# A change to a kernel

A Trainium2 kernel in raw Bass. Each change is traced through the code before it is run; then its result is given, and at the end why.

## The inputs

From the reference program:

~~~python
D_MODEL = 1024
BATCH = 1
SEQ = 256
DEPTH = 2
DIFF_HEADS = 4
DIFF_HEAD_DIM = 64
DIFF_V_DIM = 2 * DIFF_HEAD_DIM
DIFF_WIDTH = DIFF_HEADS * DIFF_V_DIM
WIN_HEADS = 8
WIN_KV_HEADS = 2
WIN_GROUP = WIN_HEADS // WIN_KV_HEADS
WIN_HEAD_DIM = 64
WIN_WIDTH = WIN_HEADS * WIN_HEAD_DIM
WINDOW = 128
BLOCK = 128
REL_BUCKETS = 32
REL_MAX_DIST = 128
TOTAL_HEADS = DIFF_HEADS + WIN_HEADS
C_DQ = DIFF_HEADS * 2 * DIFF_HEAD_DIM
C_DK = DIFF_HEADS * 2 * DIFF_HEAD_DIM
C_DV = DIFF_WIDTH
C_WQ = WIN_WIDTH
C_WK = WIN_KV_HEADS * WIN_HEAD_DIM
C_WV = WIN_KV_HEADS * WIN_HEAD_DIM
C_GATE = 2 * D_MODEL
IN_COLS = C_DQ + C_DK + C_DV + C_WQ + C_WK + C_WV + C_GATE
IN_SPLITS = (C_DQ, C_DQ + C_DK, C_DQ + C_DK + C_DV, C_DQ + C_DK + C_DV + C_WQ,
             C_DQ + C_DK + C_DV + C_WQ + C_WK, C_DQ + C_DK + C_DV + C_WQ + C_WK + C_WV)
N_GROUPS = 4
EXPERTS_PER_GROUP = 8
N_EXPERTS = N_GROUPS * EXPERTS_PER_GROUP
TOP_K = 2
EXPERT_HIDDEN = 512
MOE_BLOCK = 128
RMS_EPS = 1e-6
def setup_inputs(seed: int = 0) -> dict:
    key = jax.random.key(seed)
    ks = jax.random.split(key, 20)
    def nrm(k, shape, s):
        return jax.random.normal(k, shape, jnp.float32) * s
    L, D, F, E = DEPTH, D_MODEL, EXPERT_HIDDEN, N_EXPERTS
    return {
        'x': nrm(ks[0], (BATCH, SEQ, D), 1.0),
        'w_in': nrm(ks[1], (L, D, IN_COLS), D ** -0.5),
        'diff_lambda': nrm(ks[2], (L, 4, DIFF_HEAD_DIM), 0.1),
        'diff_subln': 1.0 + nrm(ks[3], (L, DIFF_V_DIM), 0.02),
        'win_sink': nrm(ks[4], (L, WIN_HEADS), 0.5),
        'w_branch_diff': nrm(ks[5], (L, DIFF_WIDTH, D), DIFF_WIDTH ** -0.5),
        'w_branch_win': nrm(ks[6], (L, WIN_WIDTH, D), WIN_WIDTH ** -0.5),
        'w_out': nrm(ks[7], (L, D, D), D ** -0.5),
        'rel_bias': nrm(ks[8], (REL_BUCKETS, TOTAL_HEADS), 0.5),
        'norm_mix': 1.0 + nrm(ks[9], (L, D), 0.02),
        'norm_ffn': 1.0 + nrm(ks[10], (L, D), 0.02),
        'w_router_group': nrm(ks[11], (L, D, N_GROUPS), D ** -0.5),
        'b_router_group': nrm(ks[12], (L, N_GROUPS), 0.01),
        'w_router_expert': nrm(ks[13], (L, D, E), D ** -0.5),
        'b_router_expert': nrm(ks[14], (L, E), 0.01),
        'w_exp_gate': nrm(ks[15], (L, E, D, F), D ** -0.5),
        'w_exp_up': nrm(ks[16], (L, E, D, F), D ** -0.5),
        'w_exp_down': nrm(ks[17], (L, E, F, D), F ** -0.5),
        'norm_final': 1.0 + nrm(ks[18], (D,), 0.02),
    }
def setup_inputs(seed=0):
    import zlib
    import numpy as np
    out = dict(_drawn_inputs(seed))
    spreads = {}
    factors = {'win_sink': 8.0, 'b_router_group': 2.926, 'norm_final': 8.506, 'b_router_expert': 3.342}
    for name, (base, spread) in spreads.items():
        noise = np.random.default_rng([zlib.crc32(name.encode()), seed]).standard_normal(out[name].shape)
        drawn = base * np.exp(spread * noise) if base else spread * noise
        out[name] = __import__('jax').numpy.asarray(drawn.astype(out[name].dtype))
    for name, factor in factors.items():
        out[name] = (out[name] * factor).astype(out[name].dtype)
    return out
~~~

## The kernel

This version passes the check below. Parts that the changes do not touch are left out, as marked.

~~~python
import math
from contextlib import ExitStack
import concourse.bass as bass
import numpy as np
from concourse import mybir
F32 = mybir.dt.float32
I32 = mybir.dt.int32
U32 = mybir.dt.uint32
ALU = mybir.AluOpType
ACT = mybir.ActivationFunctionType
AX = mybir.AxisListType
P = 128
DEPTH, S, D = 2, 256, 1024
TT = S // P
KD = D // P
DH, WH, KVH, HD = 4, 8, 2, 64
DW = DH * 2 * HD
WINDOW, BUCKETS = 128, 32
HEADS = DH + WH
GROUPS, PER_GROUP = 4, 8
E = GROUPS * PER_GROUP
F = 512
KF = F // P
SCALE = HD ** -0.5
EPS = 1e-6
NEG = -1e30
C_DQ, C_DK, C_DV, C_WQ = 0, DW, 2 * DW, 3 * DW
C_WKV = 4 * DW
C_GATE = C_WKV + 2 * KVH * HD
IN_COLS = C_GATE + 2 * D
REL = 2 * S - 1
SPAN = 3 * P
RING = 6
UNITS_MIX = 12
QUAD = 4
QUADS = E // QUAD
TURNS_MIX = UNITS_MIX // RING
TURNS_QUAD = 3 * QUAD // RING
TURNS_FIRST = 1
LATE_TURNS = 2
TURNS_LAYER = TURNS_MIX + TURNS_FIRST + TURNS_QUAD * (QUADS - 1)
UNIT = KD * 512
SLOTS = 32
ROUNDS = S // SLOTS
ITEMS = DH + WH // 2
GATE_TILES = 2 * KD
RG = 8
RW = RG + E
X_LOADED = 3
QKV_OUT = 17
EARLY = 15
QKV_ACT = (QKV_OUT + 1) // 2
QKV_DVE = QKV_OUT // 2
ADDS_MIX = 2 * TT
ADDS_LAYER = ADDS_MIX + QUADS * 2 * TT
DVE_STEPS_MIX = 53
T_ID, T_TRI, T_ONES, T_IOTA = 0, P, 2 * P, 3 * P
T_GROUP = T_IOTA + S
T_LI = T_GROUP + E
T_OMLI = T_LI + DEPTH
T_W = T_OMLI + DEPTH
def lambda_init(layer):
    return 0.8 - 0.6 * math.exp(-0.3 * layer)
def shape_tables():
    t = np.zeros((P, T_W), np.float32)
    i = np.arange(P)
    t[i, T_ID + i] = 1.0
    t[:, T_TRI:T_TRI + P] = i[:, None] < i[None, :]
    t[:, T_ONES:T_ONES + P] = 1.0
    t[:, T_IOTA:T_IOTA + S] = 1 + np.arange(S)
    t[:, T_GROUP:T_GROUP + E] = 1 + np.arange(E) // PER_GROUP
    for layer in range(DEPTH):
        t[:, T_LI + layer] = lambda_init(layer)
        t[:, T_OMLI + layer] = 1.0 - lambda_init(layer)
    hot = np.zeros((BUCKETS + 1, REL), np.float32)
    half, exact = BUCKETS // 2, BUCKETS // 4
# ... lines 77 to 90 left out
def build(nc, A, out):
    ds = bass.ds
    with ExitStack() as ctx:
        def sb(name, shape, dt=F32):
            return ctx.enter_context(nc.sbuf_tensor(name, shape, dt))
        def pb(name, shape):
            return ctx.enter_context(nc.psum_tensor(name, shape, F32))
        def sem(name):
            return ctx.enter_context(nc.semaphore(name))
        ring = sb("ring", [P, RING, 8, 512])
        late = sb("late", [P, 2 * UNIT + HEADS * SPAN])
        tab = sb("tab", [P, T_W])
        gain_mix = sb("gain_mix", [P, D])
        gain_ffn = sb("gain_ffn", [P, D])
        sub_g = sb("sub_g", [P, DEPTH])
        sinks = sb("sinks", [P, DEPTH, WH])
        lam2 = sb("lam2", [P, DEPTH, 2])
        neg_lam = sb("neg_lam", [P, DEPTH])
        w_r = sb("w_r", [P, DEPTH, KD, RW])
        b_r = sb("b_r", [P, DEPTH, RW])
        relx = sb("relx", [BUCKETS + 1, HEADS])
        eps_c = sb("eps_c", [P, 1])
        warm = sb("warm", [P, 1])
        x = sb("x", [P, TT, D])
        h = sb("h", [P, TT, D])
        hT = sb("hT", [P, KD, S])
        ss = sb("ss", [P, TT])
        rs = sb("rs", [P, TT])
        kdup = sb("kdup", [P, KVH, S])
        wv = sb("wv", [P, TT, KVH * HD])
# ... lines 121 to 124 left out
        sinkexp = sb("sinkexp", [P, 2, 4])
        rec = sb("rec", [P, 2, 4])
        lg = sb("lg", [P, TT, RW])
        masked = sb("masked", [P, TT, E])
# ... lines 129 to 140 left out
        def view(name, tensor, start, shape, rows=P):
            pattern = "p " + " ".join("abcd"[:len(tensor.shape) - 1]) + " -> p (" + " ".join("abcd"[:len(tensor.shape) - 1]) + ")"
            flat = tensor[...].rearrange(pattern) if len(tensor.shape) > 2 else tensor[...]
            flat = flat[0:rows, start:start + math.prod(shape)]
            if len(shape) == 1:
                return flat
            names = "abcd"[:len(shape)]
            return flat.rearrange("p (" + " ".join(names) + ") -> p " + " ".join(names),
                                  **dict(zip(names, shape)))
# ... lines 150 to 163 left out
        junk = (view("junk_mix", hT, 0, (D,)), view("junk_ffn", gates, g2, (D,)))
        lamp = view("lamp", late, UNIT // 2 + DH * S, (DEPTH, 4, HD))
        xg = view("xg", gates, 0, (KD, P))
        ys = view("ys", gates, D, (D,))
# ... lines 168 to 177 left out
        o_wsel = view("o_wsel", gates, g2 + 1728, (TT, SLOTS))
        ident = tab[:, T_ID:T_ID + P]
        tri = tab[:, T_TRI:T_TRI + P]
        ones = tab[:, T_ONES:T_ONES + P]
        iota = tab[:, T_IOTA:T_IOTA + S]
        hot = gates[:, 0, :, :].rearrange("p a b -> p (a b)")[0:BUCKETS + 1, 0:REL]
        f_sb = gates[:, 0, :, :].rearrange("p a b -> p (a b)")[0:HEADS, 1024:1024 + REL]
# ... lines 185 to 188 left out
        scratch = nc.dram_tensor("bias_scratch", (HEADS, 2 * S), F32)
        bias_src_in = sem("bias_src_in")
        tab_in = sem("tab_in")
        const_in = sem("const_in")
        x_in = [sem(f"x_in{t}") for t in range(TT)]
        slot_in = [sem(f"slot_in{i}") for i in range(RING)]
        late_in = [sem(f"late_in_{n}") for n in ("gate", "up", "down")]
        gu_free = sem("gu_free")
        down_free = sem("down_free")
        norm_step = sem("norm_step")
        wkv_in = sem("wkv_in")
        gain_mix_in = sem("gain_mix_in")
        gain_ffn_in = sem("gain_ffn_in")
        gain_free = sem("gain_free")
        bias_row = sem("bias_row")
        bias_row_sb = sem("bias_row_sb")
        bias_out = sem("bias_out")
        bias_in = sem("bias_in")
        lam_sums = sem("lam_sums")
        lam_exp = sem("lam_exp")
        pre_step = sem("pre_step")
        eps_ready = sem("eps_ready")
        x_added = sem("x_added")
        squared = sem("squared")
        root_ready = sem("root_ready")
        h_ready = sem("h_ready")
        hT_psum = sem("hT_psum")
        hT_act = sem("hT_act")
        hT_dve = sem("hT_dve")
        proj_done = sem("proj_done")
        proj_act = sem("proj_act")
        proj_dve = sem("proj_dve")
        gates_ready = sem("gates_ready")
# ... lines 222 to 273 left out
        def fl(a, pair):
            return a[:, 2 * pair:2 * pair + 2, :].rearrange("p a b -> p (a b)")
        def kn(s):
            return ring[:, s, :, :]
        def kw(s):
            return ring[:, s, :, :].rearrange("p k n -> p (k n)").rearrange("p (k n) -> p k n", k=KF)
        BIAS_SRC, CONSTS = 3, 4
        block = ctx.enter_context(nc.Block())
        @block.sync
        def _(sp):
            for t in range(TT):
                sp.dma_start(x[:, t, :], A["x"].rearrange("b (t p) d -> p (b t) d", p=P)[:, t, :]).then_inc(x_in[t], 16)
            MIX_PROJ = QKV_OUT + GATE_TILES
            proj_last = [4, 8, 13, QKV_OUT] + [QKV_OUT + 4 * (i + 1) for i in range(4)]
            with sp.Fori(0, DEPTH) as l:
                def expert(index, where, i):
                    name = ("w_exp_gate", "w_exp_up", "w_exp_down")[i]
                    s = 3 * where + i
                    if where == 2:
                        dst, arrives = (late_down if i == 2 else late_gu[:, i, :, :]), late_in[i]
                    else:
                        dst, arrives = (kw(s) if i == 2 else kn(s)), slot_in[s]
                    order = "o (k p) n -> p (o k) n" if i == 2 else "o (p k) n -> p (o k) n"
                    return sp.dma_start(dst, A[name].rearrange("l e a b -> (l e) a b")[
                        ds(index, 1), :, :].rearrange(order, p=P)).then_inc(arrives, 16)
                sp.wait_ge(gain_free, l * 2 + 1)
                sp.dma_start(gain_mix[:, :], A["norm_mix"][ds(l, 1), :].broadcast_to((P, D))).then_inc(gain_mix_in, 16)
                sp.wait_ge(tab_in, 16)
                sp.wait_ge(bias_src_in, 16 * BIAS_SRC)
                cols = [C_DQ, C_DK, C_DV, C_WQ] + [C_GATE + 512 * i for i in range(4)]
                for u, c in enumerate(cols):
                    if u < RING:
                        sp.wait_ge(down_free if u % 3 == 2 else gu_free, l * E + (u // 3 + 1))
                        sp.sem_inc(sp_marks, 1)
                    else:
                        sp.wait_ge(proj_done, l * MIX_PROJ + proj_last[u - RING])
                    sp.dma_start(kn(u % RING), A["w_in"][ds(l, 1), :, c:c + 512].rearrange(
                        "o (k p) n -> p (o k) n", p=P)).then_inc(slot_in[u % RING], 16)
                    if u == 1:
                        sp.dma_start(wkv[:, :, :], A["w_in"][ds(l, 1), :, C_WKV:C_GATE].rearrange(
                            "o (k p) n -> p (o k) n", p=P)).then_inc(wkv_in, 16)
                    if u == 3:
                        sp.dma_start(gain_ffn[:, :], A["norm_ffn"][ds(l, 1), :].broadcast_to((P, D))).then_inc(gain_ffn_in, 16)
                for u, name in ((8, "w_branch_diff"), (9, "w_branch_win")):
                    sp.wait_ge(proj_done, l * MIX_PROJ + proj_last[u - RING])
                    sp.dma_start(kw(u % RING), A[name][ds(l, 1), :, :].rearrange(
                        "o (k p) n -> p (o k) n", p=P)).then_inc(slot_in[u % RING], 16)
                for u, c in ((10, 0), (11, 512)):
                    sp.wait_ge(proj_done, l * MIX_PROJ + proj_last[u - RING])
                    sp.dma_start(kn(u % RING), A["w_out"][ds(l, 1), :, c:c + 512].rearrange(
                        "o (k p) n -> p (o k) n", p=P)).then_inc(slot_in[u % RING], 16)
                sp.wait_ge(proj_done, l * MIX_PROJ + proj_last[6])
# ... lines 326 to 349 left out
                with sp.Fori(0, E // 2 - 3) as pair:
                    for odd in range(2):
# ... lines 352 to 358 left out
                        expert(index, odd, 2)
            sp.wait_ge(gain_free, DEPTH * 2 + 1)
            sp.dma_start(gain_mix[:, :], A["norm_final"].unsqueeze(0).broadcast_to((P, D))).then_inc(gain_mix_in, 16)
            out_v = out.rearrange("b (t p) d -> p (b t) d", p=P)
            for t in range(TT):
                sp.wait_ge(h_ready, DEPTH * (2 * TT) + t + 1)
                sp.dma_start(out_v[:, t, :], h[:, t, :]).then_inc(y_out, 16)
            sp.wait_ge(y_out, TT * 16)
        @block.gpsimd
        def _(pool):
            pool.memset(eps_c[:, :], EPS).then_inc(eps_ready, 1)
            pool.memset(w_r[:, :, :, GROUPS:RG], 0.0).then_inc(router_pad, 1)
            pool.memset(b_r[:, :, GROUPS:RG], NEG).then_inc(router_pad, 1)
            pool.dma_start(lamp[:, :, :, :],
                           A["diff_lambda"].unsqueeze(0).broadcast_to((P, DEPTH, 4, HD))).then_inc(const_in, 16)
            pool.dma_start(sub_g[:, :], A["diff_subln"].rearrange("l p -> p l"), allow_slow_non_contiguous=True).then_inc(const_in, 16)
            pool.dma_start(sinks[:, :, :], A["win_sink"].unsqueeze(0).broadcast_to((P, DEPTH, WH))).then_inc(const_in, 16)
            pool.dma_start(b_r[:, :, RG:RW],
                           A["b_router_expert"].unsqueeze(0).broadcast_to((P, DEPTH, E))).then_inc(const_in, 16)
            pool.wait_ge(bias_row_sb, 1)
            pool.dma_start(scratch.ap()[:, 0:REL], f_sb).then_inc(bias_out, 16)
            pool.wait_ge(bias_out, 16)
            spread = bass.AP(scratch, 0, [[1, P], [2 * S, HEADS], [1, SPAN]])
            pool.dma_start(bias_t[:, :, :], spread).then_inc(bias_in, 16)
            for l in range(DEPTH):
                pool.dma_start(w_r[:, l, :, 0:GROUPS],
                               A["w_router_group"][l].rearrange("(p k) n -> p k n", p=P)).then_inc(router_in, 16)
                pool.dma_start(w_r[:, l, :, RG:RW],
                               A["w_router_expert"][l].rearrange("(p k) n -> p k n", p=P)).then_inc(router_in, 16)
            pool.dma_start(b_r[:, :, 0:GROUPS],
                           A["b_router_group"].unsqueeze(0).broadcast_to((P, DEPTH, GROUPS))).then_inc(router_in, 16)
            for l in range(1, DEPTH):
                pool.wait_ge(proj_done, l * (QKV_OUT + GATE_TILES) + 1)
                pool.dma_start(bias_t[:, :, :], spread).then_inc(bias_in, 16)
        @block.tensor
        def _(pe):
            pe.wait_ge(bias_src_in, 16 * BIAS_SRC)
            pe.matmul(psA[0:HEADS, 0, 0:REL], relx[:, :], hot, start=True, stop=True).then_inc(bias_row, 1)
            pe.wait_ge(tab_in, 16)
            def transposes(l, norm, t):
                pe.wait_ge(h_ready, l * (2 * TT) + (norm * TT + t + 1))
                dst = psT if t == 0 else psO
                for b in range(2):
                    for k in range(4):
                        i = pe.transpose(dst[:, b, k * P:(k + 1) * P], h[:, t, (4 * b + k) * P:(4 * b + k + 1) * P], ident)
                    i.then_inc(hT_psum, 1)
            def hT_copied(l, norm, t):
                pe.wait_ge(hT_act, l * (2 * TT) + (norm * TT + t + 1))
                pe.wait_ge(hT_dve, l * (2 * TT) + (norm * TT + t + 1))
            def proj_bank_free(l, n):
                m = n - 2
                if m < 0:
                    return
                if m < QKV_OUT and m % 2:
                    pe.wait_ge(proj_dve, l * QKV_DVE + (m // 2 + 1))
                else:
                    done = m // 2 + 1 if m < QKV_OUT else QKV_ACT + m - QKV_OUT + 1
                    pe.wait_ge(proj_act, l * (QKV_ACT + GATE_TILES) + done)
            def slot_loaded(l, u):
                pe.wait_ge(slot_in[u % RING], l * (16 * TURNS_LAYER) + 16 * (u // RING + 1))
            def feature_tile(l, n, w):
                proj_bank_free(l, n)
                for k in range(KD):
                    i = pe.matmul(psA[:, n % 2, 0:S], w[:, k, :], hT[:, k, :], start=(k == 0), stop=(k == KD - 1))
                return i.then_inc(proj_done, 1)
            def token_tile(l, n, t, w, width):
                proj_bank_free(l, n)
                for k in range(KD):
                    i = pe.matmul(psA[:, n % 2, 0:width], hT[:, k, t * P:(t + 1) * P], w[:, k, :],
                                  start=(k == 0), stop=(k == KD - 1))
                return i.then_inc(proj_done, 1)
# ... lines 430 to 442 left out
            def turn_weights(l, i):
                pe.wait_ge(a_ready, l * ITEMS + (i + 1))
                if i:
                    pe.wait_ge(aT_ready, l * ITEMS + i)
                comps = 1 if i < DH else 2
                for c in range(comps):
                    for kt in range(TT):
                        for qt in range(TT):
                            m = pe.transpose(psT[:, c, kt * S + qt * P:kt * S + (qt + 1) * P],
                                             p_s[:, i % 2, c, qt, kt * P:(kt + 1) * P], ident)
                m.then_inc(aT_psum, 1)
# ... lines 454 to 467 left out
            def sum_squares(l, pair):
                pe.wait_ge(o_squared, l * DH + 2 * pair + 2)
                if pair:
                    pe.wait_ge(oss_read, l + 1)
                pe.matmul(psO[:, 1, :], ones, fl(osq, pair), start=True, stop=True).then_inc(oss_done, 1)
            def expert_up(x_cols, gu):
                for k in range(KD):
                    for g in range(4):
                        m = pe.matmul(psT[SLOTS * g:SLOTS * (g + 1), 0, 0:2 * P], x_cols(k),
                                      gu[:, :, k, g * P:(g + 1) * P], start=(k == 0), stop=(k == KD - 1))
                return m
            def expert_down(dn):
                for j in range(KF):
                    for g in range(4):
                        m = pe.matmul(psT[SLOTS * g:SLOTS * (g + 1), 1, 0:S], hidT[:, SLOTS * j:SLOTS * (j + 1)],
                                      dn[:, j, g * S:(g + 1) * S], start=(j == 0), stop=(j == KF - 1))
                return m
            over = pe.alloc_register("over_rounds_pe")
            pe.reg_mov(over, 0)
            with pe.Fori(0, DEPTH) as l:
# ... lines 488 to 546 left out
                def wout(t, half):
                    slot_loaded(l, 10 + half)
                    if t:
                        pe.wait_ge(x_added, l * ADDS_LAYER + (X_LOADED + half + 1))
                    for k in range(KD):
                        m = pe.matmul(psS[:, half, :], mT[:, k, t * P:(t + 1) * P], kn((10 + half) % RING)[:, k, :],
                                      start=(k == 0), stop=(k == KD - 1))
                    m.then_inc(wout_done, 1)
                def router(t, ks):
                    hT_copied(l, 1, t)
                    for k in ks:
                        m = pe.matmul(psA[:, t, 0:RW], hT[:, k, t * P:(t + 1) * P],
                                      w_r[:, ds(l, 1), k, :].rearrange("p o n -> p (o n)"), start=(k == 0), stop=(k == KD - 1))
                    if k == KD - 1:
                        m.then_inc(logits_done, 1)
                pe.wait_ge(m_ready, l * KD + KD)
                pe.wait_ge(router_in, 16 * (2 * DEPTH + 1))
                pe.wait_ge(router_pad, 2)
                wout(0, 0)
# ... lines 566 to 676 left out
        def _(act):
            def square_row(l, norm, t, added):
                act.wait_ge(x_added, added + 2 * t)
                act.activation(junk[norm], x[:, t, :], ACT.Square, accum_out=ss[:, t:t + 1]).then_inc(squared, 1)
                act.wait_ge(squared, l * (2 * TT) + (norm * TT + t + 1))
                act.activation(rs[:, t:t + 1], ss[:, t:t + 1], ACT.Sqrt, bias=eps_c[:, :], scale=1.0 / D).then_inc(root_ready, 1)
            def copy_hT(l, norm, t):
                act.wait_ge(hT_psum, l * 8 + (norm * 4 + 2 * t + 1))
                src = psT if t == 0 else psO
                act.activation(hT[:, 0:4, t * P:(t + 1) * P], src[:, 0, :].rearrange("p (k s) -> p k s", k=4),
                               ACT.Copy).then_inc(hT_act, 1)
            def exps(l, i):
                act.wait_ge(max_ready, l * ITEMS + (i + 1))
                b = i % 2
                for c in range(2):
                    for t in range(TT):
                        n = 2 * c + t
                        m = act.activation(p_s[:, b, c, t, :], p_s[:, b, c, t, :], ACT.Exp, bias=nmx[:, b, n:n + 1],
                                           accum_out=sums[:, b, n:n + 1])
                if i >= DH:
                    hd = 2 * (i - DH)
                    for c in range(2):
                        m = act.activation(sinkexp[:, b, 2 * c:2 * c + 2], nmx[:, b, 2 * c:2 * c + 2], ACT.Exp,
                                           bias=sinks[:, ds(l, 1), hd + c])
                m.then_inc(p_ready, 1)
            act.dma_start(tab[:, :], A["tables"]).then_inc(tab_in, 16)
            act.dma_start(hot, A["hot"]).then_inc(bias_src_in, 16)
            act.dma_start(relx[0:BUCKETS, :], A["rel_bias"]).then_inc(bias_src_in, 16)
            act.dma_start(relx[BUCKETS:BUCKETS + 1, :], A["window_row"]).then_inc(bias_src_in, 16)
            act.wait_ge(eps_ready, 1)
            act.activation(warm[:, :], eps_c[:, :], ACT.Sqrt)
            for t in range(TT):
                act.wait_ge(x_in[t], 16)
                act.sem_inc(x_added, 1 + t * (X_LOADED - 2))
                square_row(0, 0, t, X_LOADED - 2)
            act.wait_ge(lam_sums, 1)
            act.activation(lam2[:, :, :], lam2[:, :, :], ACT.Exp).then_inc(lam_exp, 1)
            over = act.alloc_register("over_rounds_act")
            act.reg_mov(over, 0)
            with act.Fori(0, DEPTH) as l:
                for t in range(TT):
                    copy_hT(l, 0, t)
                outs = ([qkT[:, i, :] for i in range(8)] + [None] + [wv[:, t, :] for t in range(TT)]
                        + [dv[:, t, :] for t in range(TT)] + [qkT[:, 8 + i, :] for i in range(4)])
                for n in range(0, QKV_OUT, 2):
                    if n == EARLY + 1:
                        exps(l, 0)
                    act.wait_ge(proj_done, l * (QKV_OUT + GATE_TILES) + (n + 1))
                    if outs[n] is None:
                        for kv in range(KVH):
                            for half in range(2):
                                m = act.activation(kdup[HD * half:HD * half + HD, kv, :], psA[HD * kv:HD * kv + HD, 0, 0:S], ACT.Copy)
                    else:
                        w = outs[n].shape[-1]
                        m = act.activation(outs[n], psA[:, 0, 0:w], ACT.Copy)
                    m.then_inc(proj_act, 1)
                for i in range(ITEMS):
                    if i:
                        exps(l, i)
                    if i == DH + 1:
                        act.wait_ge(oss_done, l * 2 + 2)
                        act.activation(fl(osq, 0), fl(osq, 0), ACT.Sqrt, bias=eps_c[:, :], scale=1.0 / (2 * HD))
                        act.activation(fl(osq, 1), psO[:, 1, :], ACT.Sqrt, bias=eps_c[:, :],
                                       scale=1.0 / (2 * HD)).then_inc(oss_root, 1)
                    for c in range(2):
# ... lines 742 to 745 left out
                        if c == 0:
                            comps = 1 if i < DH else 2
                            act.wait_ge(aT_psum, l * ITEMS + (i + 1))
                            act.activation(aT[:, 0:comps, :, :].rearrange("p c t s -> p c (t s)"), psT[:, 0:comps, :],
                                           ACT.Copy).then_inc(aT_ready, 1)
                    if i < DH:
                        act.wait_ge(o_ready, l * ITEMS + (i + 1))
                        act.activation(osq[:, i, :], odT[:, i, :], ACT.Square).then_inc(o_squared, 1)
                    if i == 2:
                        act.wait_ge(oss_done, l * 2 + 1)
                        act.activation(fl(osq, 0), psO[:, 1, :], ACT.Copy).then_inc(oss_read, 1)
                for t in range(TT):
                    square_row(l, 1, t, l * ADDS_LAYER + (X_LOADED + 2))
# ... lines 759 to 761 left out
                for t in range(TT):
                    m = act.activation(h[:, t, :], h[:, t, :], ACT.Copy, scale=rs[:, t:t + 1])
                m.then_inc(h_scaled, 1)
                for t in range(TT):
                    act.wait_ge(logits_sb, l * (2 * TT) + (t + 1))
                    act.activation(g_top[:, t, :], lg[:, t, 0:RG], ACT.Exp, bias=small[:, 0, t:t + 1],
                                   accum_out=small[:, 1, t:t + 1]).then_inc(router_exp, 1)
                act.wait_ge(logits_sb, l * (2 * TT) + 2 * TT)
                act.activation(small[:, 2, :], small[:, 2, :], ACT.Exp).then_inc(router_exp, 1)
                act.wait_ge(count_ready, l + 1)
                act.sem_inc(act_marks, 1)
                with act.Fori(0, QUADS) as q:
                    lq = act.snap(l * QUADS + q)
                    act.wait_ge(xg_psum, lq * 2 + 1)
                    act.activation(xg[:, 0:4, :], psS[:, 0, :].rearrange("p (k s) -> p k s", k=4), ACT.Copy).then_inc(xg_act, 1)
                    act.wait_ge(xg_psum, lq * 2 + 2)
                    act.activation(wT[:, :], psO[:, 1, 0:S], ACT.Copy).then_inc(wT_ready, 1)
                    for j in range(QUAD):
                        act.wait_ge(gu_done, lq * QUAD + (j + 1))
                        act.activation(sg[:, :], psT[:, 0, 0:P], ACT.Silu).then_inc(sg_ready, 1)
                        act.wait_ge(hidT_psum, lq * QUAD + (j + 1))
                        act.activation(hidT[:, :], psO[:, 0, 0:P], ACT.Copy).then_inc(hidT_ready, 1)
                        act.wait_ge(down_done, lq * QUAD + (j + 1))
                        for g in range(2):
# ... lines 786 to 789 left out
                        with act.If(count > SLOTS):
                            with act.Fori(1, ROUNDS) as r:
                                with act.If(count > r * SLOTS):
                                    o = act.snap(over)
                                    act.wait_ge(over_pe, o * 8 + 1)
                                    act.activation(o_xg[:, :, :].rearrange("p k s -> p (k s)"), psS[:, 0, 0:KD * SLOTS], ACT.Copy)
                                    act.activation(o_wT[:, :], psO[0:SLOTS, 1, 0:S], ACT.Copy).then_inc(over_act, 1)
                                    act.wait_ge(over_pe, o * 8 + 2)
                                    act.activation(sg[:, :], psT[:, 0, 0:P], ACT.Silu).then_inc(over_act, 1)
                                    act.wait_ge(over_pe, o * 8 + 3)
                                    act.activation(hidT[:, :], psO[:, 0, 0:P], ACT.Copy).then_inc(over_act, 1)
                                    act.wait_ge(over_pe, o * 8 + 4)
                                    for g in range(4):
                                        m = act.activation(o_ys[:, g * S:(g + 1) * S], psT[SLOTS * g:SLOTS * (g + 1), 1, 0:S], ACT.Copy)
                                    m.then_inc(over_act, 1)
                                    act.reg_add(over, over, 1)
# ... lines 806 to 809 left out
                        with act.Else():
                            act.nop()
                act.activation(warm[:, :], eps_c[:, :], ACT.Sqrt)
                nl = act.snap(l + 1)
                for t in range(TT):
                    square_row(nl, 0, t, nl * ADDS_LAYER + (X_LOADED - 2))
        @block.vector
        def _(dve):
            class Steps:
                def __init__(self, semaphore, base):
                    self.semaphore, self.base, self.n = semaphore, base, 0
                def then(self, ins):
                    self.n += 1
                    ins.then_inc(self.semaphore, 1)
                    dve.wait_ge(self.semaphore, self.base + self.n)
                def then_alone(self, ins):
                    self.then(ins)
                    dve.sem_inc(dve_marks, 1)
            def norm_rows(l):
                dve.wait_ge(gain_mix_in, l * 16 + 16)
                st = Steps(norm_step, l * TT)
                for t in range(TT):
                    dve.wait_ge(root_ready, l * (2 * TT) + (t + 1))
                    st.then(dve.reciprocal(rs[:, t:t + 1], rs[:, t:t + 1]))
                    dve.scalar_tensor_tensor(h[:, t, :], x[:, t, :], rs[:, t:t + 1], gain_mix[:, :], ALU.mult,
                                             ALU.mult).then_inc(h_ready, 1)
            dve.sem_inc(gain_free, 1)
            dve.sem_inc(gu_free, 2)
            dve.sem_inc(down_free, 2)
            pre = Steps(pre_step, 0)
            norm_rows(0)
            dve.wait_ge(bias_row, 1)
            dve.tensor_copy(f_sb, psA[0:HEADS, 0, 0:REL]).then_inc(bias_row_sb, 1)
            dve.wait_ge(tab_in, 16)
            dve.wait_ge(const_in, 16 * CONSTS)
            for l in range(DEPTH):
                for i in range(2):
                    pre.then(dve.tensor_tensor(lamp[:, l, 2 * i, :], lamp[:, l, 2 * i, :], lamp[:, l, 2 * i + 1, :], ALU.mult))
                    m = dve.tensor_reduce(lam2[:, l, i:i + 1], lamp[:, l, 2 * i, :], AX.X, ALU.add)
            m.then_inc(lam_sums, 1)
            dve.wait_ge(lam_exp, 1)
            pre.then(dve.tensor_tensor(neg_lam[:, :], lam2[:, :, 1], lam2[:, :, 0], ALU.subtract))
            pre.then(dve.tensor_tensor(neg_lam[:, :], neg_lam[:, :], tab[:, T_LI:T_LI + DEPTH], ALU.subtract))
            pre.then(dve.tensor_tensor(sub_g[:, :], sub_g[:, :], tab[:, T_OMLI:T_OMLI + DEPTH], ALU.mult))
            def copy_hT(l, norm, t):
                dve.wait_ge(hT_psum, l * 8 + (norm * 4 + 2 * t + 2))
                src = psT if t == 0 else psO
                dve.tensor_copy(hT[:, 4:8, t * P:(t + 1) * P],
                                src[:, 1, :].rearrange("p (k s) -> p k s", k=4)).then_inc(hT_dve, 1)
            def backwards(head, heads, t):
                last = SPAN - 1 - (1 - t) * P
                step = SPAN if heads > 1 else 0
                return bass.AP(late, 2 * UNIT + head * SPAN + last, [[2 * UNIT + HEADS * SPAN, P], [step, 2], [-1, S]])
            def logits_out(l, i, st):
                b = i % 2
                dve.wait_ge(scores_done, l * ITEMS + (i + 1))
                for t in range(TT):
                    bias = backwards(i, 1, t) if i < DH else backwards(DH + 2 * (i - DH), 2, t)
                    m = dve.scalar_tensor_tensor(p_s[:, b, :, t, :], psS[:, :, t * S:(t + 1) * S], SCALE, bias,
                                                 ALU.mult, ALU.add)
                m.then_inc(scores_read, 1)
                dve.wait_ge(scores_read, l * ITEMS + (i + 1))
                st.then(dve.tensor_reduce(mx[:, b, :], p_s[:, b, :, :, :].rearrange("p c t s -> p (c t) s"), AX.X, ALU.max))
                if i >= DH:
                    hd = 2 * (i - DH)
                    st.then(dve.tensor_tensor(mx[:, b, :].rearrange("p (c t) -> p c t", c=2),
                                              mx[:, b, :].rearrange("p (c t) -> p c t", c=2),
                                              sinks[:, ds(l, 1), hd:hd + 2].rearrange("p o c -> p (o c)").unsqueeze(2)
                                              .broadcast_to((P, 2, TT)), ALU.max))
                dve.tensor_scalar(nmx[:, b, :], mx[:, b, :], -1.0, None, ALU.mult).then_inc(max_ready, 1)
            def weights(l, i, st):
                b = i % 2
                dve.wait_ge(p_ready, l * ITEMS + (i + 1))
                if i >= DH:
                    st.then(dve.tensor_tensor(sums[:, b, :], sums[:, b, :], sinkexp[:, b, :], ALU.add))
                st.then(dve.reciprocal(rec[:, b, :], sums[:, b, :]))
                if i < DH:
                    st.then(dve.tensor_scalar(rec[:, b, 2:4], rec[:, b, 2:4], neg_lam[:, ds(l, 1)], None, ALU.mult))
                    for t in range(TT):
                        m = dve.tensor_scalar(p_s[:, b, 1, t, :], p_s[:, b, 1, t, :], rec[:, b, 2 + t:3 + t], None, ALU.mult)
                    st.then(m)
                    for t in range(TT):
                        m = dve.scalar_tensor_tensor(p_s[:, b, 0, t, :], p_s[:, b, 0, t, :], rec[:, b, t:t + 1],
                                                     p_s[:, b, 1, t, :], ALU.mult, ALU.add)
                else:
                    v = p_s[:, b, :, :, :].rearrange("p c t s -> p (c t) s")
                    m = dve.tensor_tensor(v, v, rec[:, b, :].unsqueeze(2).broadcast_to((P, 4, S)), ALU.mult)
                m.then_inc(a_ready, 1)
            over = dve.alloc_register("over_rounds_dve")
            dve.reg_mov(over, 0)
            with dve.Fori(0, DEPTH) as l:
                st = Steps(dve_step, dve.snap(l * DVE_STEPS_MIX))
                for t in range(TT):
                    copy_hT(l, 0, t)
                outs = ([qkT[:, i, :] for i in range(8)] + [None] + [wv[:, t, :] for t in range(TT)]
                        + [dv[:, t, :] for t in range(TT)] + [qkT[:, 8 + i, :] for i in range(4)])
                for n in range(1, QKV_OUT, 2):
                    if n == EARLY:
                        dve.wait_ge(bias_in, l * 16 + 16)
                        logits_out(l, 0, st)
                    dve.wait_ge(proj_done, l * (QKV_OUT + GATE_TILES) + (n + 1))
                    w = outs[n].shape[-1]
                    dve.tensor_copy(outs[n], psA[:, 1, 0:w]).then_inc(proj_dve, 1)
                for i in range(ITEMS):
                    weights(l, i, st)
                    if i + 1 < ITEMS:
                        logits_out(l, i + 1, st)
                    if i > DH:
                        dve.wait_ge(oss_root, l + 1)
                        for head in {DH + 1: (0,), DH + 2: (1,), DH + 3: (2, 3)}[i]:
                            st.then(dve.reciprocal(osq[:, head, :], osq[:, head, :]))
                            m = dve.scalar_tensor_tensor(odT[:, head, :], odT[:, head, :], sub_g[:, ds(l, 1)], osq[:, head, :],
                                                         ALU.mult, ALU.mult)
                        if i == ITEMS - 1:
                            m.then_inc(od_ready, 1)
                    dve.wait_ge(av_done, l * ITEMS + (i + 1))
# ... lines 926 to 928 left out
                for c in range(KD):
                    dve.wait_ge(branch_done, l * KD + (c + 1))
                    dve.scalar_tensor_tensor(mtmp[:, c % 2, :, :], gates[:, :, c, :], 1.0,
                                             psA[:, c % 2, :].rearrange("p (b s) -> p b s", b=2),
                                             ALU.add, ALU.mult).then_inc(branch_read, 1)
                    dve.wait_ge(branch_read, l * KD + (c + 1))
                    dve.tensor_tensor(mT[:, c, :], mtmp[:, c % 2, 0, :], mtmp[:, c % 2, 1, :], ALU.add).then_inc(m_ready, 1)
                dve.wait_ge(gain_ffn_in, l * 16 + 16)
                def by_feature(a, order, half):
                    return a.rearrange("q " + order + " -> q p k", k=KD)[:, half * (P // 2):(half + 1) * (P // 2), :]
                for t in range(TT):
                    for half in range(2):
                        n = 2 * t + half + 1
                        dve.wait_ge(wout_done, l * 2 * TT + n)
                        c = slice(half * 512, half * 512 + 512)
                        dve.scalar_tensor_tensor(x[:, t, c], psS[:, half, :], 0.5, x[:, t, c], ALU.mult, ALU.add).then_inc(x_added, 1)
                        dve.wait_ge(x_added, l * ADDS_LAYER + (X_LOADED + n))
                        m = dve.tensor_tensor(by_feature(h[:, t, :], "(k p)", half), by_feature(x[:, t, :], "(p k)", half),
                                              by_feature(gain_ffn[:, :], "(p k)", half), ALU.mult)
                    m.then_inc(h_ready, 1)
                    if t == 0:
# ... lines 950 to 957 left out
                for t in range(TT):
                    dve.wait_ge(logits_done, l * TT + (t + 1))
                    m = dve.scalar_tensor_tensor(lg[:, t, :], psA[:, t, 0:RW], rs[:, t:t + 1],
                                                 b_r[:, ds(l, 1), :].rearrange("p o n -> p (o n)"), ALU.mult, ALU.add)
                st.then_alone(m)
                for t in range(TT):
# ... lines 964 to 984 left out
                st.then(m)
                dve.tensor_tensor(small[:, 2, :], e_top[:, :, 1], e_top[:, :, 0], ALU.subtract).then_inc(logits_sb, 2)
                st.then(dve.tensor_scalar(e_place[:, :, :], e_at[:, :, 0:2], 1.0, None, ALU.add))
                for t in range(TT):
                    for c in range(2):
                        m = dve.tensor_scalar(hot_e[:, t, c, :], iota[:, 0:E], e_place[:, t, c:c + 1], None, ALU.is_equal)
                st.then(m)
                dve.tensor_tensor(mask[:, :, :], hot_e[:, :, 0, :], hot_e[:, :, 1, :], ALU.add).then_inc(mask_ready, 1)
                dve.wait_ge(router_exp, l * (TT + 1) + (TT + 1))
                st.then(dve.tensor_scalar(small[:, 3, :], small[:, 2, :], 1.0, None, ALU.add))
# ... lines 995 to 1012 left out
                with dve.Fori(0, QUADS) as q:
# ... lines 1014 to 1026 left out
                    for j in range(QUAD):
                        dve.wait_ge(sg_ready, lq * QUAD + (j + 1))
                        dve.tensor_tensor(hid[:, :], sg[:, :], psT[:, 0, P:2 * P], ALU.mult).then_inc(hid_ready, 1)
                        dve.wait_ge(down_done, lq * QUAD + (j + 1))
                        for g in (2, 3):
# ... lines 1032 to 1035 left out
                        with dve.If(count > SLOTS):
                            with dve.Fori(1, ROUNDS) as r:
                                with dve.If(count > r * SLOTS):
# ... lines 1039 to 1047 left out
                                    dve.wait_ge(over_act, o * 4 + 2)
                                    dve.tensor_tensor(hid[:, :], sg[:, :], psT[:, 0, P:2 * P], ALU.mult).then_inc(over_dve, 1)
                                    for t in range(TT):
                                        for half in range(2):
                                            dve.wait_ge(over_pe, o * 8 + (5 + 2 * t + half))
                                            c = slice(half * 512, half * 512 + 512)
                                            dve.tensor_tensor(x[:, t, c], x[:, t, c], psA[:, half, :], ALU.add).then_inc(over_dve, 1)
                                    dve.wait_ge(over_dve, o * 6 + 6)
                                    dve.reg_add(over, over, 1)
# ... lines 1057 to 1062 left out
                    for t in range(TT):
                        for half in range(2):
                            dve.wait_ge(comb_done, lq * (2 * TT) + (2 * t + half + 1))
                            c = slice(half * 512, half * 512 + 512)
                            dve.tensor_tensor(x[:, t, c], x[:, t, c], psA[:, half, :], ALU.add).then_inc(x_added, 1)
                    dve.wait_ge(x_added, l * ADDS_LAYER + q * (2 * TT) + (ADDS_MIX + 2 * TT + X_LOADED))
                    dve.sem_inc(dve_marks, 1)
                norm_rows(dve.snap(l + 1))
_INS = ["x", "w_in", "diff_lambda", "diff_subln", "win_sink", "w_branch_diff", "w_branch_win", "w_out", "rel_bias",
        "norm_mix", "norm_ffn", "w_router_group", "b_router_group", "w_router_expert", "b_router_expert",
        "w_exp_gate", "w_exp_up", "w_exp_down", "norm_final"]
def kernel(**inputs):
# ... lines 1075 to 1078 left out
    tables, hot, window_row = shape_tables()
    for name, a in [(n, inputs[n]) for n in _INS] + [("tables", tables), ("hot", hot), ("window_row", window_row)]:
        a = np.ascontiguousarray(a)
        arrays[f"in_{name}_dram"] = a
        aps[name] = nc.dram_tensor(f"in_{name}_dram", a.shape, mybir.dt.from_np(a.dtype), kind="ExternalInput").ap()
    out = nc.dram_tensor("out_0_dram", (1, S, D), F32, kind="ExternalOutput").ap()
# ... lines 1085 to 1088 left out
~~~

## The check

Each version is built for the chip and then run in the instruction-level simulator with its race detector on. The run must end, and the outputs must be finite and agree with the reference within bounds. A version can fail by a data race, a semaphore race, a deadlock, NaN or inf, wrong values, a read of memory that it has not written, or a refusal by the build. The simulator fills memory that was never written with NaN and refuses most reads of bytes that still belong to an earlier tile.

## Change 1, to the kernel above

~~~diff
--- before.py
+++ after.py
@@ -53,7 +53,7 @@
 QKV_DVE = QKV_OUT // 2
 ADDS_MIX = 2 * TT
 ADDS_LAYER = ADDS_MIX + QUADS * 2 * TT
-DVE_STEPS_MIX = 53
+DVE_STEPS_MIX = 55
 T_ID, T_TRI, T_ONES, T_IOTA = 0, P, 2 * P, 3 * P
 T_GROUP = T_IOTA + S
 T_LI = T_GROUP + E
@@ -105,7 +105,8 @@
         sub_g = sb("sub_g", [P, DEPTH])
         sinks = sb("sinks", [P, DEPTH, WH])
         lam2 = sb("lam2", [P, DEPTH, 2])
-        neg_lam = sb("neg_lam", [P, DEPTH])
+        lam_e = sb("lam_e", [P, 2])
+        neg_lam = sb("neg_lam", [P, 1])
         w_r = sb("w_r", [P, DEPTH, KD, RW])
         b_r = sb("b_r", [P, DEPTH, RW])
         relx = sb("relx", [BUCKETS + 1, HEADS])
@@ -206,6 +207,7 @@
         bias_in = sem("bias_in")
         lam_sums = sem("lam_sums")
         lam_exp = sem("lam_exp")
+        sub_ready = sem("sub_ready")
         pre_step = sem("pre_step")
         eps_ready = sem("eps_ready")
         x_added = sem("x_added")
@@ -283,6 +285,8 @@
         def _(sp):
             for t in range(TT):
                 sp.dma_start(x[:, t, :], A["x"].rearrange("b (t p) d -> p (b t) d", p=P)[:, t, :]).then_inc(x_in[t], 16)
+                if t == 0:
+                    sp.dma_start(tab[:, :], A["tables"]).then_inc(tab_in, 16)
             MIX_PROJ = QKV_OUT + GATE_TILES
             proj_last = [4, 8, 13, QKV_OUT] + [QKV_OUT + 4 * (i + 1) for i in range(4)]
             with sp.Fori(0, DEPTH) as l:
@@ -298,8 +302,7 @@
                         ds(index, 1), :, :].rearrange(order, p=P)).then_inc(arrives, 16)
                 sp.wait_ge(gain_free, l * 2 + 1)
                 sp.dma_start(gain_mix[:, :], A["norm_mix"][ds(l, 1), :].broadcast_to((P, D))).then_inc(gain_mix_in, 16)
-                sp.wait_ge(tab_in, 16)
-                sp.wait_ge(bias_src_in, 16 * BIAS_SRC)
+                sp.wait_ge(x_in[TT - 1], 16)
                 cols = [C_DQ, C_DK, C_DV, C_WQ] + [C_GATE + 512 * i for i in range(4)]
                 for u, c in enumerate(cols):
                     if u < RING:
@@ -375,6 +378,13 @@
             pool.dma_start(sinks[:, :, :], A["win_sink"].unsqueeze(0).broadcast_to((P, DEPTH, WH))).then_inc(const_in, 16)
             pool.dma_start(b_r[:, :, RG:RW],
                            A["b_router_expert"].unsqueeze(0).broadcast_to((P, DEPTH, E))).then_inc(const_in, 16)
+            pool.wait_ge(const_in, 16 * CONSTS)
+            pool.wait_ge(tab_in, 16)
+            for l in range(DEPTH):
+                for i in range(2):
+                    pool.tensor_tensor(lamp[:, l, 2 * i, :], lamp[:, l, 2 * i, :], lamp[:, l, 2 * i + 1, :],
+                                       ALU.mult).then_inc(pre_step, 1)
+            pool.tensor_tensor(sub_g[:, :], sub_g[:, :], tab[:, T_OMLI:T_OMLI + DEPTH], ALU.mult).then_inc(sub_ready, 1)
             pool.wait_ge(bias_row_sb, 1)
             pool.dma_start(scratch.ap()[:, 0:REL], f_sb).then_inc(bias_out, 16)
             pool.wait_ge(bias_out, 16)
@@ -699,18 +709,15 @@
                         m = act.activation(sinkexp[:, b, 2 * c:2 * c + 2], nmx[:, b, 2 * c:2 * c + 2], ACT.Exp,
                                            bias=sinks[:, ds(l, 1), hd + c])
                 m.then_inc(p_ready, 1)
-            act.dma_start(tab[:, :], A["tables"]).then_inc(tab_in, 16)
+            act.wait_ge(eps_ready, 1)
+            act.activation(warm[:, :], eps_c[:, :], ACT.Sqrt)
             act.dma_start(hot, A["hot"]).then_inc(bias_src_in, 16)
             act.dma_start(relx[0:BUCKETS, :], A["rel_bias"]).then_inc(bias_src_in, 16)
             act.dma_start(relx[BUCKETS:BUCKETS + 1, :], A["window_row"]).then_inc(bias_src_in, 16)
-            act.wait_ge(eps_ready, 1)
-            act.activation(warm[:, :], eps_c[:, :], ACT.Sqrt)
             for t in range(TT):
                 act.wait_ge(x_in[t], 16)
                 act.sem_inc(x_added, 1 + t * (X_LOADED - 2))
                 square_row(0, 0, t, X_LOADED - 2)
-            act.wait_ge(lam_sums, 1)
-            act.activation(lam2[:, :, :], lam2[:, :, :], ACT.Exp).then_inc(lam_exp, 1)
             over = act.alloc_register("over_rounds_act")
             act.reg_mov(over, 0)
             with act.Fori(0, DEPTH) as l:
@@ -720,6 +727,9 @@
                         + [dv[:, t, :] for t in range(TT)] + [qkT[:, 8 + i, :] for i in range(4)])
                 for n in range(0, QKV_OUT, 2):
                     if n == EARLY + 1:
+                        act.wait_ge(lam_sums, DEPTH * 2)
+                        act.activation(lam_e[:, :], lam2[:, ds(l, 1), :].rearrange("p o c -> p (o c)"),
+                                       ACT.Exp).then_inc(lam_exp, 1)
                         exps(l, 0)
                     act.wait_ge(proj_done, l * (QKV_OUT + GATE_TILES) + (n + 1))
                     if outs[n] is None:
@@ -836,21 +846,9 @@
             dve.sem_inc(gain_free, 1)
             dve.sem_inc(gu_free, 2)
             dve.sem_inc(down_free, 2)
-            pre = Steps(pre_step, 0)
             norm_rows(0)
             dve.wait_ge(bias_row, 1)
             dve.tensor_copy(f_sb, psA[0:HEADS, 0, 0:REL]).then_inc(bias_row_sb, 1)
-            dve.wait_ge(tab_in, 16)
-            dve.wait_ge(const_in, 16 * CONSTS)
-            for l in range(DEPTH):
-                for i in range(2):
-                    pre.then(dve.tensor_tensor(lamp[:, l, 2 * i, :], lamp[:, l, 2 * i, :], lamp[:, l, 2 * i + 1, :], ALU.mult))
-                    m = dve.tensor_reduce(lam2[:, l, i:i + 1], lamp[:, l, 2 * i, :], AX.X, ALU.add)
-            m.then_inc(lam_sums, 1)
-            dve.wait_ge(lam_exp, 1)
-            pre.then(dve.tensor_tensor(neg_lam[:, :], lam2[:, :, 1], lam2[:, :, 0], ALU.subtract))
-            pre.then(dve.tensor_tensor(neg_lam[:, :], neg_lam[:, :], tab[:, T_LI:T_LI + DEPTH], ALU.subtract))
-            pre.then(dve.tensor_tensor(sub_g[:, :], sub_g[:, :], tab[:, T_OMLI:T_OMLI + DEPTH], ALU.mult))
             def copy_hT(l, norm, t):
                 dve.wait_ge(hT_psum, l * 8 + (norm * 4 + 2 * t + 2))
                 src = psT if t == 0 else psO
@@ -884,7 +882,7 @@
                     st.then(dve.tensor_tensor(sums[:, b, :], sums[:, b, :], sinkexp[:, b, :], ALU.add))
                 st.then(dve.reciprocal(rec[:, b, :], sums[:, b, :]))
                 if i < DH:
-                    st.then(dve.tensor_scalar(rec[:, b, 2:4], rec[:, b, 2:4], neg_lam[:, ds(l, 1)], None, ALU.mult))
+                    st.then(dve.tensor_scalar(rec[:, b, 2:4], rec[:, b, 2:4], neg_lam[:, :], None, ALU.mult))
                     for t in range(TT):
                         m = dve.tensor_scalar(p_s[:, b, 1, t, :], p_s[:, b, 1, t, :], rec[:, b, 2 + t:3 + t], None, ALU.mult)
                     st.then(m)
@@ -910,6 +908,10 @@
                     dve.wait_ge(proj_done, l * (QKV_OUT + GATE_TILES) + (n + 1))
                     w = outs[n].shape[-1]
                     dve.tensor_copy(outs[n], psA[:, 1, 0:w]).then_inc(proj_dve, 1)
+                dve.wait_ge(lam_exp, l + 1)
+                dve.wait_ge(sub_ready, 1)
+                st.then(dve.tensor_tensor(neg_lam[:, :], lam_e[:, 1:2], lam_e[:, 0:1], ALU.subtract))
+                st.then(dve.tensor_tensor(neg_lam[:, :], neg_lam[:, :], tab[:, ds(T_LI + l, 1)], ALU.subtract))
                 for i in range(ITEMS):
                     weights(l, i, st)
                     if i + 1 < ITEMS:
~~~

### Trace

1. The diff, in order.
- `DVE_STEPS_MIX` goes from 53 to 55, the per-layer base of `dve_step`.
- `neg_lam` shrinks from [P, 2] to [P, 1], and `lam_e` [P, 2] is new.
- Semaphore `sub_ready` is new.
- SP takes over the `tab` DMA after x tile 0, still with `tab_in` += 16.
- SP drops its `tab_in` and `bias_src_in` waits before the weight loads and waits on `x_in[TT - 1]` instead.
- Pool waits on `const_in` and `tab_in`, multiplies `lamp` four times (`pre_step`), and scales `sub_g` (`sub_ready`).
- ACT issues its warm Sqrt before its DMAs, loses the `tab` DMA, and loses the prologue Exp of `lam2` with its wait.
- ACT gains, at `n == EARLY + 1`, a wait on `lam_sums` and an Exp from `lam2` into `lam_e`, with `lam_exp` += 1.
- DVE loses the prologue block: waits on `tab_in`, `const_in` and `lam_exp`, the products, the reduces into `lam2`, the `lam_sums` increment, two `neg_lam` subtractions and the `sub_g` scaling.
- `weights` reads `neg_lam[:, :]`.
- DVE gains, after its projection copies, waits on `lam_exp` and `sub_ready` and two `neg_lam` steps.

2. Step count. The layer body gains exactly two `st.then` calls, both for `neg_lam`, on every trip. Layer 0 starts at base 0 and layer 1 at base 55, so 53 + 2 agrees with the constant. The prologue's `pre` steps were on `pre_step`, a different semaphore, and do not enter this count.

3. The moved `tab` load. The increment is still 16 and is now issued by SP between x tiles 0 and 1. PE waits `pe.wait_ge(tab_in, 16)` before any transpose that reads `ident`. DVE no longer waits on `tab_in` directly. Its printed `tab` readers, the `T_LI` subtraction and `iota`, come after `dve.wait_ge(sub_ready, 1)`. Pool raises `sub_ready` only after its own `pool.wait_ge(tab_in, 16)`, so the order carries over.

4. SP's removed waits. Does a ring load rely on `tab_in` or `bias_src_in`? The destinations are `ring`, `wkv`, the gain tiles and, in `expert`, also `late_gu` and `late_down`, while `hot` is a view of `gates` and `relx` is its own tensor. PE separately waits `bias_src_in` at 16 * 3 = 48 before the bias matmul. No printed reader of those bytes depended on SP's waits. `x_in[1]` reaches 16 from the DMA that SP has already issued, so the replacement wait is met.

5. Pool's new work. `const_in` receives four DMAs on Pool, 4 * 16 = 64, which is the full total, so the wait covers all four. Each product writes `lamp[:, l, 2 * i, :]` in place from SBUF operands on the same partitions. The four products touch disjoint rows (l, 0) and (l, 2), and read rows 1 and 3, which nobody writes. The Trainium skill's page "GPSIMD Engine Reference" warns that successive Pool instructions are no barrier across cores; here each core stays on its own 16 partitions. The operands are legal: no PSUM is involved. `sub_g` has its DMA covered by `const_in`, and DVE reads it after `sub_ready`. The views that share `late` with `lamp` are in left-out lines, so their later overlap cannot be traced.

6. `pre_step` after the change. Pool raises it to 4. The only printed waits on it came from `pre = Steps(pre_step, 0)`, which the diff removes. Nobody printed now waits on `pre_step`. So which instruction turns the products into sums?

7. The writer of `lam2`. Before, the writes were `m = dve.tensor_reduce(lam2[:, l, i:i + 1], ...)`, four of them, followed by ACT's in-place Exp. Both are removed. Among the added lines, `lam2` appears only as the input of ACT's Exp: `lam2[:, ds(l, 1), :]`. Pool's block ends at the product and does not reduce. The hunk offsets add up without a missing hunk: +10 at 836/846, less 12 lines gives -2 at 884/882 and 910/908. Thus no added reduce sits in an unprinted place of the diff.

8. The producer of `lam_sums`. The sole printed increment was `m.then_inc(lam_sums, 1)` in the removed DVE block, and the old waiter needed only 1. The new waiter is `act.wait_ge(lam_sums, DEPTH * 2)`, which needs 4. No added line increments `lam_sums`: Pool increments `pre_step` and `sub_ready`, ACT increments `lam_exp`, and DVE's additions use `dve_step`. The semaphore therefore stays at 0 in the visible program.

9. ACT's run in layer 0. `QKV_OUT` is 17 and `EARLY` is 15. The loop visits n = 0, 2, ..., 14 and copies eight outputs. At n = 16, the last trip, it meets the wait for 4 against 0 and stops. The Exp that would read the unwritten `lam2` is behind this wait, so that read is never reached. `lam_exp` stays 0 and `exps(0, 0)` is not issued, so `p_ready` stays 0.

10. The other engines. DVE visits n = 1, 3, ..., 15, with `logits_out(0, 0)` at 15, and then waits `dve.wait_ge(lam_exp, 1)`. Only the stalled ACT can raise it. `a_ready` needs `weights`, which is behind that wait, so PE's `turn_weights(0, 0)` cannot pass its first wait either. `proj_act` stops at 8, one short of the 9 that layer 0's QKV part should give. Nothing left can release ACT; the stall does not depend on timing.

11. Remaining reads. `lam_e` is written by ACT's Exp before `lam_exp` and read by DVE after it, so its pairing would be sound. `sinks` for ACT's Exp bias was ordered through the old DVE `const_in` wait and `lam_sums`; the new chain is meant to use `lam_sums` again and is behind the same stall.

12. Weighing. The certain fault is the orphaned `lam_sums` wait on ACT in layer 0, met on every schedule before the unwritten `lam2` could be read. An overlap of `lamp` inside `late` is only possible and undecided by the printed lines. The forecast is a hang with ACT at `lam_sums >= 4` and DVE at `lam_exp >= 1`.

Verdict before the run: it deadlocks (chance of passing: 3 in 100).

### Result

The version deadlocked.

~~~text
DeadlockException: Deadlock detected!
simulate(): machine quiescent with 5 timeline(s) still parked — deadlock:
  The program has branches, so an instruction said to be still to come may never run.
  Core 0: ACT is stuck at I-4602 (FusedRegOps, just before kernel.py:731): lam_sums (Sem125) is 0 and must be >= 4. Nothing found on this core adds to it.
  Core 0: DVE is stuck at I-3582 (EventSemaphore, just before kernel.py:913): lam_exp (Sem126) is 0 and must be >= 1. ACT I-2935 (Activation, kernel.py:731) would add 1, but comes 2 instructions after I-4602, where ACT is stuck.
  Core 0: PE is stuck at I-573 (RegisterAlu, just before kernel.py:432): proj_act (Sem138) is 8 and must be >= 9. ACT I-2896 (Activation, kernel.py:741) adds 1 on each pass of its loop, and ACT is stuck in that loop at I-4602; 24 more instructions would add to it.
  Core 0: PL is stuck at I-327 (DMACopy, kernel.py:402): proj_done (Sem137) is 17 and must be >= 34. PE I-377 (Matmult, kernel.py:432) adds 1 on each pass of its loop, and PE is stuck in that loop at I-573; 32 more instructions would add to it.
  Core 0: SP is stuck at I-4531 (FusedRegOps, just before kernel.py:326): proj_done (Sem137) is 17 and must be >= 21. PE I-377 (Matmult, kernel.py:432) adds 1 on each pass of its loop, and PE is stuck in that loop at I-573; 32 more instructions would add to it.
~~~

## Trying a fix

Steps 7 and 8 found it: the four reduces into `lam2` went without replacement, so `lam_sums` is 0 against 4 on ACT. The message's `lam_exp` 0 against 1 on DVE follows. The repair restores them on DVE, behind Pool's four `pre_step` increments, each adding 1.

~~~diff
--- before.py
+++ after.py
@@ -850,4 +850,8 @@
             dve.wait_ge(bias_row, 1)
             dve.tensor_copy(f_sb, psA[0:HEADS, 0, 0:REL]).then_inc(bias_row_sb, 1)
+            dve.wait_ge(pre_step, DEPTH * 2)
+            for l in range(DEPTH):
+                for i in range(2):
+                    dve.tensor_reduce(lam2[:, l, i:i + 1], lamp[:, l, 2 * i, :], AX.X, ALU.add).then_inc(lam_sums, 1)
             def copy_hT(l, norm, t):
                 dve.wait_ge(hT_psum, l * 8 + (norm * 4 + 2 * t + 2))
~~~

Four reduces raise `lam_sums` to the 4 that ACT needs, after Pool raised `pre_step` to 4. Pool waits there only for DMAs, so no cycle arises. Placed before `copy_hT`, the `lamp` reads precede the layer 0 projections that wait for `hT_dve`; `sinks` and `b_r` are ordered through `const_in` again. `dve_step` keeps its 55. The remaining risks are an overlap in left-out `late` views and a second fault behind the hang. Chance of passing: 88 in 100.

The patched version passed the check.

The run confirms that four reduces meet the count of 4 and that no second fault follows in the simulator; the patched version was not run on a chip. It cures the fault. Given up is DVE's freedom to reach `copy_hT` before the constants' DMAs and Pool's products. ACT could sum instead, with `accum_out` as in `square_row`. That layer 0's projections wait for `hT_dve` rests partly on left-out calls.

## Why change 1 failed

The rule, from the code and the message, is that a wait for a count above 0 with no producer is never met. Before the change, DVE's last reduce raised the semaphore once, after the products it had itself waited for, and ACT asked for only that one. A chip would hang too: the Trainium skill's page "Debugging Trainium Hangs" names unsatisfiable semaphore waits as a cause of hangs. This was not run on a chip.

The trace in hindsight. The forecast was right. Step 8 decided it: it compared the new wait with every increment in the diff and found none. Steps 9 and 10 gave the values of `lam_sums`, `lam_exp` and `proj_act` that the message prints; its `proj_done` counts for PL and SP were not forecast. The `lamp` overlap in step 5 rested on left-out lines. The patched version keeps that view of `late`, reads it on DVE before the layer loop, and passed; that settles the doubt for this placement and for the simulator only.

To carry over. When a computation moves to another engine and its old block is deleted, list each semaphore and buffer that block produced and find the new increment and the new write for each one that is still awaited or read, with the count the new wait asks for.
